# Top-k threshold search in the sparse-attention phase: how the search level is reached as an integer

A Trainium2 kernel in raw Bass, reviewed for correctness before it was run.

## The reference

~~~python
import math
import jax, jax.numpy as jnp
from jax import lax
import numpy as np
D_MODEL = 1024
BATCH = 1
SEQ = 1024
DEPTH = 2
DEC_BATCH = 1
DEC_SEQ = 32
PAST_LEN = 128
CHUNK = 64
N_MIXERS = 2
N_LAYERS_A = (DEPTH + 1) // 2
N_LAYERS_B = DEPTH // 2
A_HEADS = 16
A_HEAD_DIM = D_MODEL // A_HEADS
A_KV_HEADS = 4
A_GROUP = A_HEADS // A_KV_HEADS
IDX_HEADS = 8
IDX_DIM = 64
TOPK_MAX = 256
A_QBLOCK = CHUNK
A_Q_COLS = A_HEADS * A_HEAD_DIM
A_KV_COLS = A_KV_HEADS * A_HEAD_DIM
IDX_Q_COLS = IDX_HEADS * IDX_DIM
A_SPLITS = (A_Q_COLS, A_Q_COLS + A_KV_COLS, A_Q_COLS + 2 * A_KV_COLS,
            A_Q_COLS + 2 * A_KV_COLS + IDX_Q_COLS, A_Q_COLS + 2 * A_KV_COLS + IDX_Q_COLS + IDX_DIM)
A_IN_COLS = A_SPLITS[-1] + IDX_HEADS
IDX_SCALE = IDX_DIM ** -0.5 * IDX_HEADS ** -0.5
B_HEADS = 8
B_HEAD_DIM = D_MODEL // (2 * B_HEADS)
B_QBLOCK = 128
B_IN_COLS = 3 * B_HEADS * 2 * B_HEAD_DIM
D_FF = -(-8 * D_MODEL // (3 * 256)) * 256
PLE_DIM = 256
ALPHA = (2 * DEPTH) ** 0.25
BETA = (8 * DEPTH) ** -0.25
LN_EPS = 1e-5
kernel_name = "dsa_diffattn_deepnorm_streaming_step"
def alibi_slopes(n_heads):
    return jnp.asarray(2.0 ** (-8.0 * np.arange(1, n_heads + 1) / n_heads), dtype=jnp.float32)
def chunk_limit(pos):
    return (pos // CHUNK + 1) * CHUNK
def layer_norm(x, g, b):
    xf = x.astype(jnp.float32)
    mu = jnp.mean(xf, axis=-1, keepdims=True)
    var = jnp.mean(jnp.square(xf - mu), axis=-1, keepdims=True)
    return ((xf - mu) * lax.rsqrt(var + LN_EPS) * g + b).astype(x.dtype)
def rms_norm(x, g):
    xf = x.astype(jnp.float32)
    return xf * lax.rsqrt(jnp.mean(jnp.square(xf), axis=-1, keepdims=True) + LN_EPS) * g
def dsa_project(x, w_in):
    B, T, _ = x.shape
    q, k, v, qi, ki, wi = jnp.split(x @ w_in, list(A_SPLITS), axis=-1)
    q = q.reshape(B, T, A_KV_HEADS, A_GROUP, A_HEAD_DIM)
    k = k.reshape(B, T, A_KV_HEADS, A_HEAD_DIM)
    v = v.reshape(B, T, A_KV_HEADS, A_HEAD_DIM)
    qi = qi.reshape(B, T, IDX_HEADS, IDX_DIM)
    return q, k, v, qi, ki, wi
def dsa_attend(q, qi, wi, q_pos, k, v, ki, n_sel):
    B, T = q.shape[:2]
    L = k.shape[1]
    key_pos = jnp.arange(L, dtype=jnp.int32)
    limit = chunk_limit(q_pos)
    admissible = key_pos[None, :] < limit[:, None]
    dots = jnp.einsum('bthd,bsd->bths', qi, ki, preferred_element_type=jnp.float32)
    score = jnp.einsum('bths,bth->bts', jax.nn.relu(dots), wi.astype(jnp.float32) * IDX_SCALE)
    score = jnp.where(admissible[None], score, -jnp.inf)
    _, sel = lax.top_k(score, n_sel)
    valid = sel < limit[None, :, None]
    gather = jax.vmap(lambda kb, ib: jnp.take(kb, ib, axis=0))
    k_sel = gather(k, sel)
    v_sel = gather(v, sel)
    logits = jnp.einsum('btcgd,btkcd->btcgk', q, k_sel,
                        preferred_element_type=jnp.float32) * (A_HEAD_DIM ** -0.5)
    dist = jnp.abs(q_pos[None, :, None] - sel).astype(jnp.float32)
    slopes = alibi_slopes(A_HEADS).reshape(A_KV_HEADS, A_GROUP)
    logits = logits - slopes[None, None, :, :, None] * dist[:, :, None, None, :]
    logits = jnp.where(valid[:, :, None, None, :], logits, -jnp.inf)
    probs = jax.nn.softmax(logits, axis=-1).astype(v.dtype)
    out = jnp.einsum('btcgk,btkcd->btcgd', probs, v_sel)
    return out.reshape(B, T, A_HEADS * A_HEAD_DIM)
def mixer_a_prompt(x, w_in, w_out, n_sel):
    B, S, _ = x.shape
    q, k, v, qi, ki, wi = dsa_project(x, w_in)
    nb = S // A_QBLOCK
    def to_blocks(t):
        return jnp.moveaxis(t.reshape(B, nb, A_QBLOCK, *t.shape[2:]), 1, 0)
    def body(args):
        qb, qib, wib, blk = args
        q_pos = blk * A_QBLOCK + jnp.arange(A_QBLOCK, dtype=jnp.int32)
        return dsa_attend(qb, qib, wib, q_pos, k, v, ki, n_sel)
    out = lax.map(body, (to_blocks(q), to_blocks(qi), to_blocks(wi), jnp.arange(nb, dtype=jnp.int32)))
    out = jnp.moveaxis(out, 0, 1).reshape(B, S, A_Q_COLS)
    return out @ w_out, k, v, ki
def mixer_a_sample(x, cache_k, cache_v, cache_ki, w_in, w_out, n_sel):
    B, T, _ = x.shape
    P = cache_k.shape[1]
    q, k, v, qi, ki, wi = dsa_project(x, w_in)
    k_all = jnp.concatenate([cache_k, k], axis=1)
    v_all = jnp.concatenate([cache_v, v], axis=1)
    ki_all = jnp.concatenate([cache_ki, ki], axis=1)
    q_pos = P + jnp.arange(T, dtype=jnp.int32)
    out = dsa_attend(q, qi, wi, q_pos, k_all, v_all, ki_all, n_sel)
    return out @ w_out, k, v, ki
def diff_project(x, w_in):
    B, T, _ = x.shape
    q, k, v = jnp.split(x @ w_in, 3, axis=-1)
    q = q.reshape(B, T, B_HEADS, 2, B_HEAD_DIM)
    k = k.reshape(B, T, B_HEADS, 2 * B_HEAD_DIM)
    v = v.reshape(B, T, B_HEADS, 2 * B_HEAD_DIM)
    return q, k, v
def diff_attend(q, q_pos, k, v, lam):
    B, L = k.shape[:2]
    k2 = k.reshape(B, L, B_HEADS, 2, B_HEAD_DIM)
    logits = jnp.einsum('bthmd,bshmd->bhmts', q, k2,
                        preferred_element_type=jnp.float32) * (B_HEAD_DIM ** -0.5)
    key_pos = jnp.arange(L, dtype=jnp.int32)
    dist = jnp.abs(q_pos[:, None] - key_pos[None, :]).astype(jnp.float32)
    slopes = alibi_slopes(B_HEADS)
    logits = logits - slopes[None, :, None, None, None] * dist
    admissible = key_pos[None, :] < chunk_limit(q_pos)[:, None]
    logits = jnp.where(admissible, logits, -jnp.inf)
    probs = jax.nn.softmax(logits, axis=-1)
    attn = probs[:, :, 0] - lam * probs[:, :, 1]
    return jnp.einsum('bhts,bshe->bthe', attn.astype(v.dtype), v)
def diff_lambda(lam_params, lambda_init):
    lp = lam_params.astype(jnp.float32)
    return jnp.exp(jnp.sum(lp[0] * lp[1])) - jnp.exp(jnp.sum(lp[2] * lp[3])) + lambda_init
def diff_finish(out, subln_g, w_out, lambda_init, dtype):
    B, T = out.shape[:2]
    o = rms_norm(out, subln_g) * (1.0 - lambda_init)
    return o.astype(dtype).reshape(B, T, B_HEADS * 2 * B_HEAD_DIM) @ w_out
def mixer_b_prompt(x, w_in, lam_params, subln_g, w_out, lambda_init):
    B, S, _ = x.shape
    q, k, v = diff_project(x, w_in)
    lam = diff_lambda(lam_params, lambda_init)
    nb = S // B_QBLOCK
    qb = jnp.moveaxis(q.reshape(B, nb, B_QBLOCK, B_HEADS, 2, B_HEAD_DIM), 1, 0)
    def body(args):
        qblk, blk = args
        q_pos = blk * B_QBLOCK + jnp.arange(B_QBLOCK, dtype=jnp.int32)
        return diff_attend(qblk, q_pos, k, v, lam)
    out = lax.map(body, (qb, jnp.arange(nb, dtype=jnp.int32)))
    out = jnp.moveaxis(out, 0, 1).reshape(B, S, B_HEADS, 2 * B_HEAD_DIM)
    return diff_finish(out, subln_g, w_out, lambda_init, x.dtype), k, v
def mixer_b_sample(x, cache_k, cache_v, w_in, lam_params, subln_g, w_out, lambda_init):
    B, T, _ = x.shape
    P = cache_k.shape[1]
    q, k, v = diff_project(x, w_in)
    lam = diff_lambda(lam_params, lambda_init)
    k_all = jnp.concatenate([cache_k, k], axis=1)
    v_all = jnp.concatenate([cache_v, v], axis=1)
    q_pos = P + jnp.arange(T, dtype=jnp.int32)
    out = diff_attend(q, q_pos, k_all, v_all, lam)
    return diff_finish(out, subln_g, w_out, lambda_init, x.dtype), k, v
def channel_and_ple(x, p, w13, w2, w_ple, w_gate, g, b):
    gate, up = jnp.split(x @ w13, 2, axis=-1)
    ffn = (jax.nn.silu(gate) * up) @ w2
    ple = jax.nn.sigmoid(x @ w_gate) * (p @ w_ple)
    return layer_norm(ALPHA * x + ffn + ple, g, b)
def setup_inputs(seed: int = 0) -> dict:
    key = jax.random.key(seed)
    ks = jax.random.split(key, 24)
    n = jax.random.normal
    f32 = jnp.float32
    return {
        'x_prompt': n(ks[0], (BATCH, SEQ, D_MODEL), f32),
        'x_sample': n(ks[1], (DEC_BATCH, DEC_SEQ, D_MODEL), f32),
        'cache_a_k': n(ks[2], (N_LAYERS_A, DEC_BATCH, PAST_LEN, A_KV_HEADS, A_HEAD_DIM), f32),
        'cache_a_v': n(ks[3], (N_LAYERS_A, DEC_BATCH, PAST_LEN, A_KV_HEADS, A_HEAD_DIM), f32),
        'cache_a_kidx': n(ks[4], (N_LAYERS_A, DEC_BATCH, PAST_LEN, IDX_DIM), f32),
        'cache_b_k': n(ks[5], (N_LAYERS_B, DEC_BATCH, PAST_LEN, B_HEADS, 2 * B_HEAD_DIM), f32),
        'cache_b_v': n(ks[6], (N_LAYERS_B, DEC_BATCH, PAST_LEN, B_HEADS, 2 * B_HEAD_DIM), f32),
        'p_prompt': n(ks[7], (DEPTH, BATCH, SEQ, PLE_DIM), f32),
        'p_sample': n(ks[8], (DEPTH, DEC_BATCH, DEC_SEQ, PLE_DIM), f32),
        'a_w_in': n(ks[9], (N_LAYERS_A, D_MODEL, A_IN_COLS), f32) * D_MODEL ** -0.5,
        'a_w_out': n(ks[10], (N_LAYERS_A, A_Q_COLS, D_MODEL), f32) * (A_Q_COLS ** -0.5 * BETA),
        'b_w_in': n(ks[11], (N_LAYERS_B, D_MODEL, B_IN_COLS), f32) * D_MODEL ** -0.5,
        'b_lambda': n(ks[12], (N_LAYERS_B, 4, B_HEAD_DIM), f32) * 0.1,
        'b_subln': 1.0 + 0.02 * n(ks[13], (N_LAYERS_B, 2 * B_HEAD_DIM), f32),
        'b_w_out': n(ks[14], (N_LAYERS_B, 2 * B_HEADS * B_HEAD_DIM, D_MODEL), f32) * ((2 * B_HEADS * B_HEAD_DIM) ** -0.5 * BETA),
        'ffn_w13': n(ks[15], (DEPTH, D_MODEL, 2 * D_FF), f32) * D_MODEL ** -0.5,
        'ffn_w2': n(ks[16], (DEPTH, D_FF, D_MODEL), f32) * (D_FF ** -0.5 * BETA),
        'ple_w_proj': n(ks[17], (DEPTH, PLE_DIM, D_MODEL), f32) * (PLE_DIM ** -0.5 * BETA),
        'ple_w_gate': n(ks[18], (DEPTH, D_MODEL, D_MODEL), f32) * D_MODEL ** -0.5,
        'ln_gain': 1.0 + 0.02 * n(ks[19], (DEPTH, 2, D_MODEL), f32),
        'ln_bias': 0.02 * n(ks[20], (DEPTH, 2, D_MODEL), f32),
    }
def reference(x_prompt, x_sample, cache_a_k, cache_a_v, cache_a_kidx, cache_b_k, cache_b_v,
              p_prompt, p_sample, a_w_in, a_w_out, b_w_in, b_lambda, b_subln, b_w_out,
              ffn_w13, ffn_w2, ple_w_proj, ple_w_gate, ln_gain, ln_bias):
    S = x_prompt.shape[1]
    L_sample = cache_a_k.shape[2] + x_sample.shape[1]
    n_sel_prompt = min(TOPK_MAX, S // 4)
    n_sel_sample = min(TOPK_MAX, L_sample // 4)
    yp, ys = x_prompt, x_sample
    a_k_p, a_v_p, a_ki_p, a_k_s, a_v_s, a_ki_s = [], [], [], [], [], []
    b_k_p, b_v_p, b_k_s, b_v_s = [], [], [], []
    for i in range(DEPTH):
        j = i // N_MIXERS
        if i % N_MIXERS == 0:
            mp, kp, vp, kip = mixer_a_prompt(yp, a_w_in[j], a_w_out[j], n_sel_prompt)
            ms, ksm, vsm, kism = mixer_a_sample(ys, cache_a_k[j], cache_a_v[j], cache_a_kidx[j],
                                                a_w_in[j], a_w_out[j], n_sel_sample)
            a_k_p.append(kp); a_v_p.append(vp); a_ki_p.append(kip)
            a_k_s.append(ksm); a_v_s.append(vsm); a_ki_s.append(kism)
        else:
            lambda_init = 0.8 - 0.6 * math.exp(-0.3 * i)
            mp, kp, vp = mixer_b_prompt(yp, b_w_in[j], b_lambda[j], b_subln[j], b_w_out[j], lambda_init)
            ms, ksm, vsm = mixer_b_sample(ys, cache_b_k[j], cache_b_v[j], b_w_in[j], b_lambda[j],
                                          b_subln[j], b_w_out[j], lambda_init)
            b_k_p.append(kp); b_v_p.append(vp)
            b_k_s.append(ksm); b_v_s.append(vsm)
        yp = layer_norm(ALPHA * yp + mp, ln_gain[i, 0], ln_bias[i, 0])
        ys = layer_norm(ALPHA * ys + ms, ln_gain[i, 0], ln_bias[i, 0])
        yp = channel_and_ple(yp, p_prompt[i], ffn_w13[i], ffn_w2[i], ple_w_proj[i], ple_w_gate[i],
                             ln_gain[i, 1], ln_bias[i, 1])
        ys = channel_and_ple(ys, p_sample[i], ffn_w13[i], ffn_w2[i], ple_w_proj[i], ple_w_gate[i],
                             ln_gain[i, 1], ln_bias[i, 1])
    new_a_k_prompt = jnp.stack(a_k_p)
    new_a_v_prompt = jnp.stack(a_v_p)
    new_a_kidx_prompt = jnp.stack(a_ki_p)
    new_b_k_prompt = jnp.stack(b_k_p)
    new_b_v_prompt = jnp.stack(b_v_p)
    new_a_k_sample = jnp.stack(a_k_s)
    new_a_v_sample = jnp.stack(a_v_s)
    new_a_kidx_sample = jnp.stack(a_ki_s)
    new_b_k_sample = jnp.stack(b_k_s)
    new_b_v_sample = jnp.stack(b_v_s)
    return (yp, ys, new_a_k_prompt, new_a_v_prompt, new_a_kidx_prompt, new_b_k_prompt, new_b_v_prompt,
            new_a_k_sample, new_a_v_sample, new_a_kidx_sample, new_b_k_sample, new_b_v_sample)
_drawn_inputs = setup_inputs
def setup_inputs(seed=0):
    import zlib
    import numpy as np
    out = dict(_drawn_inputs(seed))
    spreads = {}
    factors = {}
    for name, (base, spread) in spreads.items():
        noise = np.random.default_rng([zlib.crc32(name.encode()), seed]).standard_normal(out[name].shape)
        drawn = base * np.exp(spread * noise) if base else spread * noise
        out[name] = __import__('jax').numpy.asarray(drawn.astype(out[name].dtype))
    for name, factor in factors.items():
        out[name] = (out[name] * factor).astype(out[name].dtype)
    return out
~~~

## The kernel before

This version read memory that it had not written, or went out of bounds:

~~~text
RuntimeError: Attempt to read data for sbuf tensor level_intA_86 (id: 62) accessed memory that's potentially conflicting with
  - levelA_79 (line 1618, 
~~~

Parts that the change does not touch are left out, as marked.

~~~python
import math
from contextlib import ExitStack
import concourse.bass as bass
from concourse import mybir
ALU = mybir.AluOpType
ACT = mybir.ActivationFunctionType
F32 = mybir.dt.float32
F32R = mybir.dt.float32r
BF16, I16, I32 = mybir.dt.bfloat16, mybir.dt.int16, mybir.dt.int32
P = 128
D = 1024
KC = D // P
SEQ, NEW, PAST = 1024, 32, 128
TOK = SEQ + NEW
PIECES = 3
TP = TOK // PIECES
QT = SEQ // P
SAMPLE = QT
CHUNK = 64
KV = 4
IDXH, IDXD = 8, 64
TOPK, TOPK_SAMPLE = 256, (PAST + NEW) // 4
BH = 8
DFF = 2816
PLE = 256
DEPTH = 2
LIMIT = 99
ALPHA = (2 * DEPTH) ** 0.25
EPS = 1e-5
BIG = 1.0e30
BARRED = -3.0e38
TAKEN = -3.3e38
TAKEN_BELOW = -3.2e38
LOWEST = -3.4e38
TINY = 2.0 ** -126
IDX_SCALE = IDXD ** -0.5 * IDXH ** -0.5
LAMBDA_INIT = 0.8 - 0.6 * math.exp(-0.3)
A_IN = 2120
QI0, KI0 = 1536, 2048
KEYCOLS = TOK + PAST
VBLK = QT + 2
VNEW, VCACHE = QT, QT + 1
# ... lines 43 to 46 left out
def logit_parts(tile):
    if tile == SAMPLE:
        return [(0, P, TOK), (P, NEW, SEQ)]
    L = keys_of(tile)
# ... lines 51 to 66 left out
PLAN = ring_plan()
# ... lines 68 to 186 left out
        act.wait_ge(s_l, 2)
        nc.scalar.activation(lsum[:, 2:4], lsum[:, 0:2], ACT.Exp).then_inc(s_l, 1)
    def vector(v):
        v.sem_inc(s_lo, 4)
        for x in range(8):
            for m in (0, 1):
                head = 4 * (2 * (x // 4) + m) + x % 4
                nc.vector.memset(c.q_scale[64 * m:64 * m + 64, x:x + 1], -0.125 * 2.0 ** ((head + 1) / 2))
        with v.Fori(0, 4) as i:
            for j in (0, 1):
                for bk, (ks, ts), b in places(i, j):
                    v.wait_ge(s_hi, 4 * i + 2 * j + b + 1)
                    nc.vector.tensor_tensor(c.x_lo[:, ks, ts], bank(c, bk).rearrange("p (k t) -> p k t", k=4),
                                            c.x_hi[:, ks, ts].bitcast(F32), ALU.subtract).then_inc(s_lo, 1)
        v.wait_ge(s_hi, 17)
        nc.vector.tensor_tensor(c.x_lo[:, :, SEQ:TOK], bank(c, 4, KC * NEW).rearrange("p (k t) -> p k t", k=KC),
                                c.x_hi[:, :, SEQ:TOK].bitcast(F32), ALU.subtract).then_inc(s_lo, 1)
        v.wait_ge(s_t, 22)
        nc.vector.tensor_copy(c.params[:, :], bank(c, 5, 66)).then_inc(s_lo, 1)
        v.wait_ge(s_lo, 22)
        nc.vector.tensor_scalar(c.rms_gain[:, :], c.params[:, 64:65], 1.0 - LAMBDA_INIT, None,
                                ALU.mult).then_inc(s_lo, 1)
        v.wait_ge(s_c, 6)
        nc.vector.scalar_tensor_tensor(out=c.dist[:, :], in0=c.dist[:, :], scalar=-1.0, in1=c.dist[:, :],
                                       op0=ALU.mult, op1=ALU.max).then_inc(s_lo, 1)
        v.wait_ge(s_par, 80)
        for m in (0, 1):
            nc.vector.tensor_tensor_reduce(lamp[:, :], lam[:, P * m:P * m + 64], lam[:, P * m + 64:P * m + P],
                                           1.0, 0.0, ALU.mult, ALU.add, lsum[:, m:m + 1]).then_inc(s_l, 1)
            v.wait_ge(s_l, m + 1)
        v.wait_ge(s_l, 3)
        nc.vector.tensor_tensor(c.neg_lam[:, :], lsum[:, 3:4], lsum[:, 2:3], ALU.subtract).then_inc(s_l, 1)
        v.wait_ge(s_l, 4)
        nc.vector.tensor_scalar(c.neg_lam[:, :], c.neg_lam[:, :], -LAMBDA_INIT, None, ALU.add).then_inc(s_l, 1)
    return sync, pool, tensor, scalar, vector
A_BLOCKS = {"keys": 19072, "vals": 28544, "v_col": 38944, "rows": 43168, "small": 47264, "shared": 47776}
def index_projection(c):
    nc = c.nc
    base = A_BLOCKS["shared"]
    qi = c.at("qi", [P, 4, TOK], F32, base)
    ki = c.at("ki", [P, KEYCOLS], F32, base + 16896)
    kw_nat = c.at("kiw_nat", [P, 9, 72], F32, base + 21632)
    cache = c.at("kidx_cache", [P, IDXD], F32, base + 24224)
    kw = c.at("kiw", [72, TOK], F32, A_BLOCKS["v_col"])
    c.qi, c.ki = qi, ki
    s_p, s_q, s_k = c.sem("idx_pieces"), c.sem("idx_queries_copied"), c.sem("idx_keys_copied")
    s_kw, s_nt, s_nat = c.sem("kiw_copied"), c.sem("kiw_transposed"), c.sem("kiw_nat_done")
    s_ca, s_out = c.sem("kidx_cache_loaded"), c.sem("kidx_stored")
    w = c.dram["a_w_in"][0].rearrange("(k p) n -> p k n", p=P)
    def sync(sp):
        for u in range(4):
            load_unit(c, sp, "index", 0, u, [(whole, w[:, :, QI0 + P * u:QI0 + P * u + P])], KC)
        load_unit(c, sp, "index", 0, 4, [(lambda t: t[:, :, 0:72], w[:, :, KI0:KI0 + 72])], KC)
        sp.wait_ge(c.phase_over, 3)
        sp.dma_start(cache[:, :], c.dram["cache_a_kidx"][0, 0]).then_inc(s_ca, 16)
        sp.wait_ge(s_nat, 3)
        sp.dma_start(c.dram["new_a_kidx_prompt"][0, 0].rearrange("(t p) d -> p t d", p=P),
                     kw_nat[:, 0:QT, 0:IDXD]).then_inc(s_out, 16)
        sp.dma_start(c.dram["new_a_kidx_sample"][0, 0], kw_nat[0:NEW, QT, 0:IDXD]).then_inc(s_out, 16)
    def pool(g):
        for u in range(5):
            split_unit(c, g, "index", 0, u, KC)
    def tensor(pe):
        for u in range(5):
            s = unit_ready(c, pe, "index", 0, u)
            for t in range(PIECES):
                b = 3 * (u % 2) + t
                if u >= 2:
                    pe.wait_ge(s_q, 3 * (u - 2) + t + 1)
                last = unit_product(c, bank(c, b, TP) if u < 4 else c.psum[0:72, 512 * b:512 * b + TP], s, KC,
                                    c.x_hi, c.x_lo, t, P if u < 4 else 72)
                piece_done(c, last, t, s_p, s)
        pe.wait_ge(s_ca, 16)
        pe.wait_ge(s_q, 12)
        nc.tensor.transpose(c.psum[0:64, 512 * 3:512 * 3 + P], cache[:, :], c.ident[:, :]).then_inc(s_nt, 1)
        pe.wait_ge(s_kw, 3)
        for t in range(9):
            b, at = (6, t) if t < 7 else (7, t - 7)
            q, n = P * t, P if t < QT else NEW
            mm = nc.tensor.transpose(bank(c, b)[0:n, 72 * at:72 * at + 72], kw[:, q:q + n], c.ident[0:72, 0:72])
            if t in (6, 8):
                mm.then_inc(s_nt, 1)
    def scalar(act):
        for u in range(4):
            for t in range(PIECES):
                await_piece(c, act, "index", 0, u, t, s_p, u)
                nc.scalar.activation(qi[:, u, piece(t)], bank(c, 3 * (u % 2) + t, TP), ACT.Copy).then_inc(s_q, 1)
        for t in range(PIECES):
            await_piece(c, act, "index", 0, 4, t, s_p, 4)
            nc.scalar.activation(kw[:, piece(t)], c.psum[0:72, 512 * t:512 * t + TP], ACT.Copy).then_inc(s_kw, 1)
        act.wait_ge(s_nt, 1)
        for m in (0, 1):
            nc.scalar.activation(ki[64 * m:64 * m + 64, TOK:KEYCOLS], c.psum[0:64, 512 * 3:512 * 3 + P],
                                 ACT.Copy).then_inc(s_k, 1)
    def vector(v):
        for t in range(PIECES):
            v.wait_ge(s_kw, t + 1)
            for m in (0, 1):
                nc.vector.tensor_copy(ki[64 * m:64 * m + 64, piece(t)], kw[0:64, piece(t)]).then_inc(s_k, 1)
        v.wait_ge(s_nt, 3)
        nc.vector.tensor_copy(kw_nat[:, 0:7, :], bank(c, 6, 504).rearrange("p (t n) -> p t n", n=72)).then_inc(s_nat, 1)
        nc.vector.tensor_copy(kw_nat[:, 7, :], bank(c, 7, 72)).then_inc(s_nat, 1)
        nc.vector.tensor_copy(kw_nat[0:NEW, 8, :], c.psum[0:NEW, 512 * 7 + 72:512 * 7 + 144]).then_inc(s_nat, 1)
        v.wait_ge(s_nat, 3)
        nc.vector.tensor_scalar(c.idx_w[:, 0:QT, :], kw_nat[:, 0:QT, 64:72], IDX_SCALE, None, ALU.mult).then_inc(s_nat, 1)
        nc.vector.tensor_scalar(c.idx_w[0:NEW, QT, :], kw_nat[0:NEW, QT, 64:72], IDX_SCALE, None,
                                ALU.mult).then_inc(s_nat, 1)
    c.kidx_stored = lambda eng: eng.wait_ge(s_out, 32)
    return sync, pool, tensor, scalar, vector, c.kidx_stored
def mixer_a(c):
    nc = c.nc
    name = "attnA"
    no = c.phase_no
    keys = c.at("keysA", [P, 2, KEYCOLS], F32, A_BLOCKS["keys"])
    vals = c.at("valsA", [P, VBLK, KV, 65], F32, A_BLOCKS["vals"])
    v_col = c.at("v_colA", [P, TOK], F32, A_BLOCKS["v_col"])
    kc_nat = c.at("k_cacheA", [P, 256], F32, A_BLOCKS["v_col"] + 4 * 800)
    o_nat = c.at("o_natA", [P, 2, 2, 2, 64], F32, A_BLOCKS["v_col"])
    k_rows = c.at("k_rowsA", [P, 2, 4, P], F32, A_BLOCKS["rows"])
    tie = c.at("tieA", [P, SEQ], BF16, A_BLOCKS["rows"])
    rank = c.at("rankA", [P, SEQ], I16, A_BLOCKS["rows"] + 2048)
    small = A_BLOCKS["small"]
    def column(nm, dt=F32, n=6):
        nonlocal small
        t = c.at(nm + "A", [P, n], dt, small)
        small += 32
        return t
    count, bound, wanted, sign = column("count"), column("bound"), column("wanted"), column("sign")
    level, missed, level_bits = column("level"), column("missed"), column("level_bits", I32)
    above, top8, lowest, inverse = column("above"), column("top8", n=8), column("lowest", n=6), column("inverse", n=8)
    bits = c.at("level_intA", [P, 6], I32, A_BLOCKS["small"] + 4 * 32)
    assert small <= A_BLOCKS["shared"]
    sh = A_BLOCKS["shared"]
    relu = [c.at(f"relu{j}", [P, SEQ], F32, sh + 24480 + 4096 * j) for j in (0, 1)]
    junk = {t: c.at(f"junk{t}", [P, keys_of(t)], BF16, sh + 2048 * (t - 2)) for t in range(2, QT)}
    prob = c.at("probA", [P, 3, 2, SEQ], F32, sh)
    pt = c.at("ptA", [P, 4, 4, P], F32, sh + 24576)
    queries = c.o_col
    S = lambda n: c.sem(n + "A")
    s_dot, s_relu, s_acc, s_top = c.sem("dots"), c.sem("relu_done"), c.sem("scores_added"), c.sem("top_steps")
    s_level, s_signs, s_flip, s_mask = S("level_set"), S("signs_counted"), S("scores_flipped"), S("mask_steps")
    s_piece, s_drained, s_rt, s_rows = S("pieces"), S("pieces_read"), S("rows_transposed"), S("rows_read")
    s_ones, s_cache, s_kout, s_vout = S("ones_set"), S("cache_loaded"), [S("k_rows_stored0"), S("k_rows_stored1")], S("v_rows_stored")
    s_logit, s_read, s_exp = S("logits"), S("logits_read"), S("exp_done")
    s_tr, s_cpa, s_cpv, s_pv = S("probs_transposed"), S("probsT_act"), S("probsT_dve"), S("outputs")
    s_inv, s_norm, s_ot, s_oe = S("sums_inverted"), S("outputs_scaled"), S("outputs_turned"), S("outputs_read")
    w = c.dram["a_w_in"][0].rearrange("(k p) n -> p k n", p=P)
    UNITS = [("K", 0), ("K", 1), ("V", 0), ("Q", 0), ("V", 1)] + [("Q", n) for n in range(1, 8)]
    ROWS_AFTER = {(1, 0, 2): (0, 0), (1, 1, 2): (0, 1), (1, 2, 2): (0, 2), (2, 0, 2): (1, 0), (2, 1, 0): (1, 1),
                  (2, 1, 2): (1, 2), (3, 0, 2): (2, 0), (3, 1, 2): (2, 1), (3, 2, 2): (2, 2), (5, 0, 2): (4, 0),
                  (5, 1, 2): (4, 1), (5, 2, 2): (4, 2)}
    row_order = list(ROWS_AFTER.values())
    subs = [(n, t, part) for n in range(12) for t in range(PIECES) for part in range(3)]
    pairs = [(t, ch) for t in (7, 6, 5, 4, 3, 2, SAMPLE) for ch in range(4)]
    ON_ACT = (6, 7)
    ON_DVE = (2, 3, 4, 5)
    ranked = list(range(2, QT))
    slope = lambda c2, m, h: 2.0 ** (-(4 * (2 * c2 + m) + h + 1) / 2)
    STEPS = 9 * 8
    def score(t):
        return c.bias[:, bias_at(t):bias_at(t) + keys_of(t)] if t < QT else c.bias[0:NEW, bias_at(t):bias_at(t) + PAST + NEW]
    def dist_of(t):
        at = P * (QT - 1 - t) if t < QT else SEQ - 2 * P
        return c.dist[:, at:at + keys_of(t)] if t < QT else c.dist[0:NEW, at:at + PAST + NEW]
    def height(t):
        return P if t < QT else NEW
    def key_parts(t):
        if t == SAMPLE:
            return [(0, P, TOK), (P, NEW, SEQ)]
        L = keys_of(t)
        return [(a, min(512, L - a), a) for a in range(0, L, 512)]
    def heads(g):
        t, p = divmod(g, 8)
        c2, j, i = p // 4, p // 2 % 2, p % 2
        return t, c2, j, i
    def groups(t):
        b = first_blocks(t)
        return [b[j:j + 4] for j in range(0, len(b), 4)]
    def turns(g):
        gs = groups(g // 8)
        return [(m, j) for m in (0, 1) for j in range(len(gs))]
    turns_before, act_before, dve_before = [0], [0], [0]
    for g in range(STEPS):
        n = len(turns(g))
        turns_before.append(turns_before[-1] + n)
        act_before.append(act_before[-1] + n // 2)
        dve_before.append(dve_before[-1] + n // 2)
    def unit(n):
        return n // 2, n % 2
    def row_tiles(r):
        return (range(0, 4), range(4, 8), (QT,))[r]
    def sync(sp):
        def weights(n):
            kind, x = UNITS[n]
            if kind == "Q":
                c2, h = x // 4, x % 4
                at = 512 * c2 + 64 * h
                parts = [(lambda t: t[:, :, 0:64], w[:, :, at:at + 64]),
                         (lambda t: t[:, :, 64:128], w[:, :, at + 256:at + 320])]
            else:
                at = (1024 if kind == "K" else 1280) + P * x
                parts = [(whole, w[:, :, at:at + P])]
            load_unit(c, sp, name, *unit(n), parts, KC)
        def k_out(x, r):
            k = 3 * x + r
            sp.wait_ge(s_rows, row_order.index((x, r)) + 1)
            cols = slice(2 * x, 2 * x + 2)
            if r < 2:
                dst = c.dram["new_a_k_prompt"][0, 0, 512 * r:512 * r + 512, cols].rearrange("(t p) h d -> p t (h d)", p=P)
                sp.dma_start(dst, k_rows[:, k % 2]).then_inc(s_kout[k % 2], 16)
            else:
                dst = c.dram["new_a_k_sample"][0, 0, :, cols].rearrange("s h d -> s (h d)")
                sp.dma_start(dst, k_rows[0:NEW, k % 2, 0]).then_inc(s_kout[k % 2], 16)
        for n in range(2):
            weights(n)
        sp.wait_ge(c.phase_over, 3 * no)
        sp.dma_start(kc_nat[:, :], c.dram["cache_a_k"][0, 0].rearrange("s h d -> s (h d)")).then_inc(s_cache, 16)
        sp.dma_start(vals[:, VCACHE, :, 0:64], c.dram["cache_a_v"][0, 0]).then_inc(s_cache, 16)
        for n in range(2, 12):
            weights(n)
            if n == 2:
                for r in range(3):
                    k_out(0, r)
            if n == 3:
                for r in range(3):
                    k_out(1, r)
        sp.wait_ge(s_rows, 12)
        for kv in range(KV):
            sp.dma_start(c.dram["new_a_v_prompt"][0, 0].rearrange("(t p) h d -> p t h d", p=P)[:, :, kv, :],
                         vals[:, 0:QT, kv, 0:64]).then_inc(s_vout, 16)
        sp.dma_start(c.dram["new_a_v_sample"][0, 0], vals[0:NEW, VNEW, :, 0:64]).then_inc(s_vout, 16)
        sp.wait_ge(s_vout, 80)
        for j in (0, 1):
            sp.wait_ge(s_kout[j], 48)
    def pool(g):
        for n in range(12):
            split_unit(c, g, name, *unit(n), KC)
    def tensor(pe):
        def dots(i):
            t, ch = pairs[i]
            q, n = P * t, height(t)
            if i >= 1:
                pe.wait_ge(s_relu, 2 * i)
            parts = key_parts(t)
            for a, size, key in parts:
                for m in (0, 1):
                    rows = slice(64 * m, 64 * m + 64)
                    mm = nc.tensor.matmul(c.psum[0:n, 1024 * m + a:1024 * m + a + size], c.qi[rows, ch, q:q + n],
                                          c.ki[rows, key:key + size], start=True, stop=True)
                    if a == parts[-1][0]:
                        mm.then_inc(s_dot, 1)
        def project(n, t, part):
            s = unit_ready(c, pe, name, *unit(n))
            q = 3 * n + t
            if part == 0 and q >= 3:
                pe.wait_ge(s_drained, q - 2)
            o = bank(c, 4 + q % 3, TP)
            terms = [(x, y, k) for k in range(KC) for x, y in ((c.w_hi, c.x_hi), (c.w_hi, c.x_lo), (c.w_lo, c.x_hi))]
            for j in range(8 * part, 8 * part + 8):
                x, y, k = terms[j]
                mm = nc.tensor.matmul(o, x[s][:, k, :], y[:, k, piece(t)], start=(j == 0), stop=(j == 23))
# ... lines 448 to 538 left out
    def scalar(act):
# ... lines 540 to 590 left out
        def take_output(grp):
            t = grp // 4
            c2, j = grp // 2 % 2, grp % 2
            n = height(t)
            act.wait_ge(s_ot, grp + 1)
            src = bank(c, 6 + grp % 2, 2 * P).rearrange("p (m q) -> p m q", m=2)[:, :, 0:n]
            dst = c.o_col[:, 4 * c2:4 * c2 + 4, P * t:P * t + n].rearrange("p (m j) q -> p m j q", j=2)[:, :, j]
            nc.scalar.activation(dst, src, ACT.Copy).then_inc(s_oe, 1)
        for i, (t, ch) in enumerate(pairs):
            n, L = height(t), keys_of(t)
            for m in (0, 1):
                act.wait_ge(s_dot, 2 * i + m + 1)
                if i >= 1:
                    act.wait_ge(s_acc, 2 * i - 1 + m)
                nc.scalar.activation(relu[m][0:n, 0:L], c.psum[0:n, 1024 * m:1024 * m + L], ACT.Relu).then_inc(s_relu, 1)
            after(subs[i])
        left = subs[len(pairs):]
        act.wait_ge(s_acc, 2 * len(pairs))
        act.wait_ge(s_flip, 1)
        for t in ON_ACT:
            nc.scalar.activation(junk[t][:, :], score(t), ACT.Sign,
                                 accum_out=count[:, t - 2:t - 1]).then_inc(s_signs, 1)
        act.wait_ge(s_flip, 2)
        for t in ON_ACT:
            nc.scalar.activation(score(t), score(t), ACT.Copy, scale=sign[:, t - 2:t - 1]).then_inc(s_signs, 1)
        for b in range(31):
            act.wait_ge(s_level, b + 1)
            if b == 0:
                act.wait_ge(s_signs, 4)
            for t in ON_ACT:
                nc.scalar.activation(junk[t][:, :], score(t), ACT.Sign, bias=level[:, t - 2:t - 1],
                                     accum_out=count[:, t - 2:t - 1]).then_inc(s_signs, 1)
            for sub in left[3 * b:3 * b + 3]:
                after(sub)
        for g in range(STEPS + 3):
            n = len(turns(g - 2)) if 2 <= g < STEPS + 2 else 0
            if n:
                copy_turned(g - 2, 0)
            if 1 <= g <= STEPS:
                exps(g - 1, 1)
            if n > 2:
                copy_turned(g - 2, 2)
            if g < STEPS:
                exps(g, 0)
            if g >= 4 and g % 2 == 0:
                take_output((g - 4) // 2)
    def vector(v):
        def rows(n, r):
            kind, x = UNITS[n]
            if kind == "V":
                return
            k, s = row_order.index((n, r)), 3 * x + r
            v.wait_ge(s_rt, k + 1)
            b = bank(c, 7)
            if s >= 2:
                v.wait_ge(s_kout[s % 2], 16 * (s // 2))
            if r < 2:
                nc.vector.tensor_copy(k_rows[:, s % 2], b.rearrange("p (t d) -> p t d", t=4)).then_inc(s_rows, 1)
            else:
                nc.vector.tensor_copy(keys[:, x, TOK:KEYCOLS], b[:, P:2 * P])
                nc.vector.tensor_copy(k_rows[0:NEW, s % 2, 0], b[0:NEW, 0:P]).then_inc(s_rows, 1)
        nc.vector.memset(vals[:, :, :, 64:65], 1.0).then_inc(s_ones, 1)
        for t in (0, 1):
            nc.vector.tensor_copy(score(t), dist_of(t)).then_inc(s_top, 1)
        v.wait_ge(s_top, 2)
        for t in (0, 1):
            nc.vector.memset(score(t)[0:64, keys_of(t) - CHUNK:keys_of(t)], BIG).then_inc(s_top, 1)
        done = 4
        for i, (t, ch) in enumerate(pairs):
            n, L = height(t), keys_of(t)
            for m in (0, 1):
                h = 2 * ch + m
                v.wait_ge(s_relu, 2 * i + m + 1)
                weight = c.idx_w[0:n, t, h:h + 1]
                if h == 0:
                    nc.vector.tensor_scalar(score(t), relu[m][0:n, 0:L], weight, None, ALU.mult).then_inc(s_acc, 1)
                else:
                    v.wait_ge(s_acc, 2 * i + m)
                    nc.vector.scalar_tensor_tensor(out=score(t), in0=relu[m][0:n, 0:L], scalar=weight, in1=score(t),
                                                   op0=ALU.mult, op1=ALU.add).then_inc(s_acc, 1)
            if ch == 3 and t < QT:
                v.wait_ge(s_acc, 2 * i + 2)
                nc.vector.memset(score(t)[0:64, L - CHUNK:L], BARRED).then_inc(s_flip if t == ON_ACT[0] else s_top, 1)
                done += t != ON_ACT[0]
            if subs[i] in ROWS_AFTER:
                rows(*ROWS_AFTER[subs[i]])
        nc.vector.memset(level[:, 0:4], 2.0).then_inc(s_top, 1)
        nc.vector.memset(level[:, 4:6], -2.0).then_inc(s_top, 1)
        done += 2
        v.wait_ge(s_top, done)
        for t in ON_DVE:
            nc.vector.tensor_scalar(junk[t][:, :], score(t), 0.0, 0.0, ALU.is_ge, ALU.add,
                                    accum_out=count[:, t - 2:t - 1]).then_inc(s_top, 1)
        done += 4
        v.wait_ge(s_top, done)
        nc.vector.tensor_scalar(above[:, 0:4], count[:, 0:4], float(TOPK), None, ALU.is_ge).then_inc(s_top, 1)
        v.wait_ge(s_signs, 2)
        for t in ON_ACT:
            nc.vector.tensor_scalar(above[:, t - 2:t - 1], count[:, t - 2:t - 1], float(2 * TOPK - keys_of(t)), None,
                                    ALU.is_ge).then_inc(s_top, 1)
        done += 3
        v.wait_ge(s_top, done)
        nc.vector.tensor_scalar(sign[:, :], above[:, :], 2.0, -1.0, ALU.mult, ALU.add).then_inc(s_flip, 1)
        for t in ranked:
            L, j = keys_of(t), slice(t - 2, t - 1)
            nc.vector.tensor_scalar(wanted[:, j], above[:, j], float(2 * TOPK - 1 - L), float(L - TOPK + 1), ALU.mult,
                                    ALU.add).then_inc(s_top, 1)
            f, o = (2.0, float(L)) if t in ON_ACT else (1.0, 0.0)
            nc.vector.tensor_scalar(bound[:, j], above[:, j], f * (2 * TOPK - 1 - L), f * (L - TOPK + 1) - o, ALU.mult,
                                    ALU.add).then_inc(s_top, 1)
        done += 12
        v.wait_ge(s_flip, 2)
        for t in ON_DVE:
            nc.vector.tensor_scalar(score(t), score(t), sign[:, t - 2:t - 1], None, ALU.mult).then_inc(s_top, 1)
        done += 4
        v.wait_ge(s_top, done)
        v.sem_inc(s_level, 1)
        for b in range(31):
            bit = 30 - b
            for t in ON_DVE:
                nc.vector.tensor_scalar(junk[t][:, :], score(t), level[:, t - 2:t - 1], 0.0, ALU.is_ge,
                                        ALU.add, accum_out=count[:, t - 2:t - 1]).then_inc(s_top, 1)
            done += 4
            v.wait_ge(s_top, done)
            v.wait_ge(s_signs, 4 + 2 * b + 2)
            nc.vector.tensor_tensor(missed[:, :], count[:, :], bound[:, :], ALU.subtract).then_inc(s_top, 1)
            v.wait_ge(s_top, done + 1)
            nc.vector.tensor_scalar(level_bits[:, :], missed[:, :], 0.0, float(2 ** bit), ALU.is_lt,
                                    ALU.mult).then_inc(s_top, 1)
            v.wait_ge(s_top, done + 2)
            nc.vector.scalar_tensor_tensor(out=bits[:, :], in0=level_bits[:, :], scalar=2 ** bit // 2, in1=bits[:, :],
                                           op0=ALU.bitwise_or, op1=ALU.bitwise_xor).then_inc(s_level, 1)
            done += 2
            v.wait_ge(s_level, b + 2)
        nc.vector.tensor_scalar(level[:, 4:6], level[:, 4:6], -1.0, None, ALU.mult).then_inc(s_top, 1)
        v.wait_ge(s_top, done + 1)
        nc.vector.scalar_tensor_tensor(out=level[:, :], in0=level[:, :], scalar=TINY, in1=level[:, :], op0=ALU.is_ge,
                                       op1=ALU.mult).then_inc(s_top, 1)
        v.wait_ge(s_top, done + 2)
        nc.vector.tensor_scalar(above[:, 4:6], level[:, 4:6], 1.25 * 2.0 ** -24, None, ALU.mult).then_inc(s_top, 1)
        v.wait_ge(s_top, done + 3)
        nc.vector.tensor_tensor(above[:, 4:6], above[:, 4:6], level[:, 4:6], ALU.add).then_inc(s_top, 1)
        done += 4
        v.wait_ge(s_top, done)
        for t in ON_ACT:
            nc.vector.tensor_scalar(junk[t][:, :], score(t), above[:, t - 2:t - 1], 0.0, ALU.is_ge,
                                    ALU.add, accum_out=count[:, t - 2:t - 1]).then_inc(s_top, 1)
        done += 2
        v.wait_ge(s_top, done)
        nc.vector.tensor_tensor(missed[:, 4:6], count[:, 4:6], wanted[:, 4:6], ALU.is_ge).then_inc(s_top, 1)
        v.wait_ge(s_top, done + 1)
        nc.vector.tensor_tensor(above[:, 4:6], above[:, 4:6], missed[:, 4:6], ALU.mult).then_inc(s_top, 1)
        v.wait_ge(s_top, done + 2)
        nc.vector.tensor_tensor(level[:, 4:6], above[:, 4:6], level[:, 4:6], ALU.max).then_inc(s_top, 1)
        done += 3
        v.wait_ge(s_top, done)
        for j in (0, 1):
            v.wait_ge(s_kout[j], 48)
        def masking(t):
            L, j = keys_of(t), t - 2
            y = score(t)
            tied, order = tie[:, 0:L], rank[:, 0:L]
            nonlocal masks
            nc.vector.tensor_scalar(y, y, level[:, j:j + 1], sign[:, j:j + 1], ALU.subtract, ALU.mult).then_inc(s_mask, 1)
            masks += 1
            yield
            v.wait_ge(s_mask, masks)
            nc.vector.tensor_scalar(tied, y, 0.0, 0.0, ALU.is_gt, ALU.add, accum_out=count[:, j:j + 1]).then_inc(s_mask, 1)
            masks += 1
            yield
            v.wait_ge(s_mask, masks)
            nc.vector.tensor_scalar(tied, y, 0.0, None, ALU.is_equal).then_inc(s_mask, 1)
            nc.vector.tensor_scalar(count[:, j:j + 1], count[:, j:j + 1], -1.0, float(TOPK), ALU.mult,
                                    ALU.add).then_inc(s_mask, 1)
            masks += 2
            yield
            v.wait_ge(s_mask, masks)
            nc.vector.tensor_tensor_scan(order, tied, tied, 0.0, ALU.bypass, ALU.add).then_inc(s_mask, 1)
            masks += 1
            yield
            v.wait_ge(s_mask, masks)
            nc.vector.scalar_tensor_tensor(out=tied, in0=order, scalar=count[:, j:j + 1], in1=tied, op0=ALU.is_gt,
                                           op1=ALU.mult).then_inc(s_mask, 1)
            masks += 1
            yield
            v.wait_ge(s_mask, masks)
            nc.vector.scalar_tensor_tensor(out=tied, in0=y, scalar=0.0, in1=tied, op0=ALU.is_lt,
                                           op1=ALU.add).then_inc(s_mask, 1)
            masks += 1
            yield
            v.wait_ge(s_mask, masks)
            nc.vector.scalar_tensor_tensor(out=y, in0=tied, scalar=BIG, in1=dist_of(t), op0=ALU.mult,
                                           op1=ALU.add).then_inc(s_mask, 1)
            masks += 1
            yield
        def mask_sample():
            nonlocal masks
            y = score(SAMPLE)
            for r in range(TOPK_SAMPLE // 8):
                v.wait_ge(s_mask, masks)
                nc.vector.max(top8[0:NEW, :], y).then_inc(s_mask, 1)
                v.wait_ge(s_mask, masks + 1)
                nc.vector.match_replace(y, top8[0:NEW, :], y, TAKEN).then_inc(s_mask, 1)
                masks += 2
                yield
            v.wait_ge(s_mask, masks)
            nc.vector.tensor_scalar(y, y, TAKEN_BELOW, BIG, ALU.is_ge, ALU.mult).then_inc(s_mask, 1)
            masks += 1
            v.wait_ge(s_mask, masks)
            nc.vector.tensor_tensor(y, y, dist_of(SAMPLE), ALU.add).then_inc(s_mask, 1)
            masks += 1
            yield
        def read_logits(g, m):
            t, c2, j, i = heads(g)
            L, n, sl = keys_of(t), height(t), g % 3
            v.wait_ge(s_logit, 2 * g + 2)
            nc.vector.tensor_tensor_reduce(prob[0:n, sl, m, 0:L], c.psum[0:n, 1024 * m:1024 * m + L], score(t),
                                           slope(c2, m, 2 * j + i), -LOWEST, ALU.add, ALU.min,
                                           lowest[0:n, 2 * sl + m:2 * sl + m + 1]).then_inc(s_read, 1)
        def copy_turned(g, k):
            t = g // 8
            m, j = turns(g)[k]
            v.wait_ge(s_tr, turns_before[g] + k + 1)
            b = bank(c, 4 + k % 2).rearrange("p (x q) -> p x q", x=4)
            if t == SAMPLE:
                nc.vector.tensor_copy(pt[:, k, 0, 0:NEW], b[:, 0, 0:NEW])
                nc.vector.tensor_copy(pt[0:NEW, k, 1, 0:NEW], b[0:NEW, 1, 0:NEW]).then_inc(s_cpv, 1)
            else:
                e = len(groups(t)[j])
                nc.vector.tensor_copy(pt[:, k, 0:e, :], b[:, 0:e]).then_inc(s_cpv, 1)
        def scale_outputs(grp):
            n = height(grp // 4)
            v.wait_ge(s_pv, turns_before[2 * grp + 2])
            o = bank(c, 6 + grp % 2, 260)[0:n].rearrange("p (x d) -> p x d", x=4)
            inv = inverse[0:n, 4 * (grp % 2):4 * (grp % 2) + 4].rearrange("p (x a) -> p x a", a=1)
            nc.vector.reciprocal(inv, o[:, :, 64:65]).then_inc(s_inv, 1)
            v.wait_ge(s_inv, grp + 1)
            nc.vector.tensor_tensor(o_nat[0:n, grp % 2].rearrange("p m i d -> p (m i) d"), o[:, :, 0:64],
                                    inv.to_broadcast([n, 4, 64]), ALU.mult).then_inc(s_norm, 1)
        masks = 0
        for _ in masking(2):
            pass
        later = None
        for g in range(STEPS + 3):
            if g % 8 == 0 and g < STEPS:
                t = g // 8
                later = masking(t + 3) if t + 3 < QT else mask_sample() if t + 3 == SAMPLE else None
                if t == 0:
                    for _ in masking(3):
                        pass
                if t >= 2:
                    v.wait_ge(s_mask, masks)
            n = len(turns(g - 2)) if 2 <= g < STEPS + 2 else 0
            if g >= 4 and g % 2 == 0:
                scale_outputs((g - 4) // 2)
            if n:
                copy_turned(g - 2, 1)
            if g < STEPS:
                read_logits(g, 0)
            if n > 2:
                copy_turned(g - 2, 3)
# ... lines 852 to 862 left out
def attention_b(c):
# ... lines 864 to 882 left out
    S = lambda n: c.sem(n + "B")
# ... lines 884 to 893 left out
    STEPS = BH * (QT + 1)
    V, K, Q = 0, 1, 2
    MAIN = 6
    ROWS = 7
    FIRST_BANKS = (6, 0, 1, 2, 3, 6, 0, 1, 6)
# ... lines 899 to 1191 left out
def out_projection(c, kind):
# ... lines 1193 to 1200 left out
    S = lambda n: c.sem(n + kind)
# ... lines 1202 to 1367 left out
def ffn(c, layer):
# ... lines 1369 to 1374 left out
    S = lambda n: c.sem(n + tag)
# ... lines 1376 to 1384 left out
    PAIRS = DFF // P // 2
# ... lines 1386 to 1584 left out
INS = ['x_prompt', 'x_sample', 'cache_a_k', 'cache_a_v', 'cache_a_kidx', 'cache_b_k', 'cache_b_v',
       'p_prompt', 'p_sample', 'a_w_in', 'a_w_out', 'b_w_in', 'b_lambda', 'b_subln', 'b_w_out',
       'ffn_w13', 'ffn_w2', 'ple_w_proj', 'ple_w_gate', 'ln_gain', 'ln_bias']
OUTS = [('y_prompt', (1, SEQ, D)), ('y_sample', (1, NEW, D)),
# ... lines 1589 to 1594 left out
def program(nc, drams):
    with ExitStack() as ctx:
# ... lines 1597 to 1599 left out
        c.sem = lambda n: ctx.enter_context(nc.semaphore(n))
        def sb(n, shape, dt=F32):
            return ctx.enter_context(nc.sbuf_tensor(n, shape, dt))
        c.x_rows = c.dram["x_prompt"].rearrange("b t d -> (b t) d")
        c.psum = ctx.enter_context(nc.psum_tensor("psum", [P, 8 * 512], F32))
# ... lines 1605 to 1664 left out
def kernel(**inputs):
# ... lines 1666 to 1671 left out
    for name in INS:
        a = _np.ascontiguousarray(inputs[name])
        arrays[f"in_{name}_dram"] = a
        drams[name] = nc.dram_tensor(f"in_{name}_dram", a.shape, _mybir.dt.from_np(a.dtype), kind="ExternalInput").ap()
    for name, shape in OUTS:
        drams[name] = nc.dram_tensor(f"out_{name}_dram", shape, F32, kind="ExternalOutput").ap()
# ... lines 1678 to 1681 left out
~~~

## The change

The threshold search for prompt tiles 2 to 7 builds the bit pattern of an fp32 level from bit 30 down to bit 0. It toggles bits with an integer or/xor and compares scores against the same word read as a float. The change drops the second SBUF tensor that was laid over the level column and uses an int32 bitcast view of the level tensor for the toggle. Integer update and float comparison then address one tensor, so the simulator sees a single owner of those bytes.

~~~diff
--- before.py
+++ after.py
@@ -313,9 +313,9 @@
         return t
     count, bound, wanted, sign = column("count"), column("bound"), column("wanted"), column("sign")
     level, missed, level_bits = column("level"), column("missed"), column("level_bits", I32)
     above, top8, lowest, inverse = column("above"), column("top8", n=8), column("lowest", n=6), column("inverse", n=8)
-    bits = c.at("level_intA", [P, 6], I32, A_BLOCKS["small"] + 4 * 32)
+    bits = level[:, :].bitcast(I32)
     assert small <= A_BLOCKS["shared"]
     sh = A_BLOCKS["shared"]
     relu = [c.at(f"relu{j}", [P, SEQ], F32, sh + 24480 + 4096 * j) for j in (0, 1)]
     junk = {t: c.at(f"junk{t}", [P, keys_of(t)], BF16, sh + 2048 * (t - 2)) for t in range(2, QT)}
@@ -717,9 +717,9 @@
             v.wait_ge(s_top, done + 1)
             nc.vector.tensor_scalar(level_bits[:, :], missed[:, :], 0.0, float(2 ** bit), ALU.is_lt,
                                     ALU.mult).then_inc(s_top, 1)
             v.wait_ge(s_top, done + 2)
-            nc.vector.scalar_tensor_tensor(out=bits[:, :], in0=level_bits[:, :], scalar=2 ** bit // 2, in1=bits[:, :],
+            nc.vector.scalar_tensor_tensor(out=bits, in0=level_bits[:, :], scalar=2 ** bit // 2, in1=bits,
                                            op0=ALU.bitwise_or, op1=ALU.bitwise_xor).then_inc(s_level, 1)
             done += 2
             v.wait_ge(s_level, b + 2)
         nc.vector.tensor_scalar(level[:, 4:6], level[:, 4:6], -1.0, None, ALU.mult).then_inc(s_top, 1)
~~~

## The check

The check is the build for the chip, then a run in the instruction-level simulator with its race detector on. The run must end, and the outputs must be finite and agree with the reference within bounds. The ways it can end:

A. it passes
B. a data race: two accesses to the same memory (SBUF, PSUM or DRAM) that nothing orders, a PSUM bank conflict among them
C. a semaphore race: a wait that different increments can meet, or an increment or clear that is not ordered with a wait and can change what the wait sees
D. deadlock or hang: instructions wait on each other for ever, whether the build finds the cycle, the simulator stops, or the run times out
E. NaN or inf turns up in an output or on the way
F. wrong values: finite, but they differ from the reference by more than the check allows
G. a read of memory that was never written or still holds another tile's data, or an access out of bounds
H. the build refuses the kernel: no space, an operand or instruction that the hardware rules do not allow, or a check of the builder such as low-precision accumulation
I. the chip stops the program with an error

## The review, before the run

**The view.** `column` advances by 32 bytes, so `level`, the fifth column, sits at `small + 128`, exactly where `level_intA` lay. `level[:, :].bitcast(I32)` keeps shape [P, 6] and element size. The kernel already bitcasts a sliced access pattern (`c.x_hi[:, ks, ts].bitcast(F32)`). Both memsets write all six columns (0:4 and 4:6) before any read, and `v.wait_ge(s_top, done)` covers them. The ownership refusal therefore goes away, and no byte of `level` is read unwritten.

**Toggle arithmetic.** In trip 0, `bit` is 30 and the level is 2.0 (0x40000000) or -2.0 (0xC0000000).
- `level_bits` is 0 or 2^30, which converts exactly to int32.
- OR with 2^29 then XOR keeps or clears bit 30 and sets trial bit 29. In trip 30 the scalar is 0, so no bit is set below bit 0.
- The sign bit is never touched, so the ScalarE columns stay negative as `bias` needs.
- By the Trainium skill's page on DVE scalar operands and raw-bit mode, an immediate in bit-vector mode is a raw 32-bit pattern. The Python int `2 ** bit // 2` must therefore reach the instruction as an integer. No visible line proves that it does.

**Order on `level` and `count`.** ScalarE reads `level` after `act.wait_ge(s_level, b + 1)`. VectorE overwrites it after `v.wait_ge(s_signs, 4 + 2 * b + 2)`. There are 2 first counts, 2 flips and 2 signs per trip, so the value matches exactly. VectorE's own counts are covered by `done += 4` and its wait, and the two short steps by `done + 1` and `done + 2`. `v.wait_ge(s_level, b + 2)` closes each trip, and the last one reaches 32. `s_level` is raised only by VectorE. ScalarE rewrites `count` only after the next level, hence after `missed` has read it.

**Search bounds.** For positive sign the bound is 256 of L. For negative sign it is L-255, at least 129 at L = 384. The 64 barred keys flipped to +3e38 cannot meet that, so the level does not climb to inf. On ScalarE, `bound` becomes 2k-L. An exact single match gives 2k-1-L and is missed, so the level ends one ulp low. The `1.25 * 2.0 ** -24` step moves 0.625 to 1.25 ulp and rounds to the next float. The recount against `wanted` decides between the two, and ties pass.

**Reused memory.**
- `junk` (up to `sh + 12288`) lies over `qi`; all dots are finished once every relu has been consumed.
- `tie` and `rank` lie over `k_rows`; both `s_kout` are waited to 48, three stores each.
- `prob` and `pt` lie over `junk` and `relu`; ScalarE's last junk write is covered by the trip-30 `s_signs` wait.
- Projections left for the search: 108 - 28 = 80, and 31 trips take up to 93.

**Masking.** `(score - level) * sign` gives score minus threshold for both signs. Barred keys stay near -3e38. Each step waits for `masks`, including before `tie` is rewritten for the next tile.

**Least trust.** The mask scheduler sets `later = masking(t + 3)`, which is tile 3 at t = 0. Directly below, `for _ in masking(3)` runs tile 3 to its end. If the omitted tail of the loop also steps `later` during g = 0..7, tile 3 is masked twice. The second pass would compare `BIG`/distance values with the old level, and 128 rows would select wrong keys with finite values. The two lines are adjacent and look deliberate, so a gate in the omitted lines is likelier, but no shown line closes this.

The earlier run stopped in the first trip of this search. Everything up to there ran, and the same instructions built. The later masking and softmax remain unproved by that run.

Chances: A 0.54, B 0.07, C 0.02, D 0.03, E 0.02, F 0.23, G 0.05, H 0.03, I 0.01.
Forecast: A

## The result

The version failed with a data race.

~~~text
RaceCondition: Single-core race (core 0)
READ(bias_55) without proper synchronization with prior op WRITE(bias_55) which is DVE instruction #396, but this READ is only synchronized with DVE instructions through #395.
Prior Instruction I-14708 : DVE TensorScalarPtr wait:S[mask_stepsA]>=15 out=[dt.float32@bias_55_set+768:[[4768, 128], [1, 512]]] in=[dt.bfloat16@tieA_73_set:[[1024, 128], [1, 512]], 1000000000000000000000000000000, dt.float32@dist_56_set+512:[[1024, 128], [1, 512]]] op0=AluOpType.mult reverse0=False op1=AluOpType.add reverse1=False apply_transpose=False is_tensor_scalar_addr=False is_scalar_tensor_tensor=True is_tensor_tensor_scan=False negate_second_output=False  update:S[mask_stepsA]++1
Current Instruction I-14713 : DVE TensorScalarPtr out=[dt.float32@bias_55_set+768:[[4768, 128], [1, 512]]] in=[dt.float32@bias_55_set+768:[[4768, 128], [1, 512]], dt.float32@levelA_79_set+1:[[6, 128], [1, 1]], dt.float32@signA_78_set+1:[[6, 128], [1, 1]]] op0=AluOpType.subtract reverse0=False op1=AluOpType.mult reverse1=False apply_transpose=False is_tensor_scalar_addr=False is_scalar_tensor_tensor=False is_tensor_tensor_scan=False negate_second_output=False  update:S[mask_stepsA]++1
~~~

## The repair

A later version passed the same check. Against the failing version:

~~~diff
--- before.py
+++ after.py
@@ -829,21 +829,18 @@
                                     inv.to_broadcast([n, 4, 64]), ALU.mult).then_inc(s_norm, 1)
         masks = 0
         for _ in masking(2):
             pass
         later = None
         for g in range(STEPS + 3):
             if g % 8 == 0 and g < STEPS:
                 t = g // 8
                 later = masking(t + 3) if t + 3 < QT else mask_sample() if t + 3 == SAMPLE else None
-                if t == 0:
-                    for _ in masking(3):
-                        pass
                 if t >= 2:
                     v.wait_ge(s_mask, masks)
             n = len(turns(g - 2)) if 2 <= g < STEPS + 2 else 0
             if g >= 4 and g % 2 == 0:
                 scale_outputs((g - 4) // 2)
             if n:
                 copy_turned(g - 2, 1)
             if g < STEPS:
                 read_logits(g, 0)
~~~

## Why

**The fault.** Tile 3 is masked twice. At `g == 0`, `t` is 0, so `later = masking(t + 3)` creates a generator for tile 3. Directly below it, `if t == 0:` with `for _ in masking(3):` runs another generator for the same tile to its end. A generator does nothing until it is stepped, so the eager pass runs first. The pass held in `later` begins when that generator is first advanced.

**Counting to the message.** One pass of `masking` for tiles 2 to 7 raises `s_mask` eight times: 1, 1, 2, 1, 1, 1, 1.
- `masking(2)`, before the loop, takes `masks` from 0 to 8.
- The eager `masking(3)` takes it from 8 to 16. Its last instruction waits for 15 and makes the sixteenth increment.

The prior instruction in the message carries `wait:S[mask_stepsA]>=15`. It reads `tieA` and multiplies by 1e30. It adds `dist_56_set+512`, which is `P * (QT - 1 - 3)`, over 512 columns. It writes `bias_55_set+768`, also 512 columns wide. That is the closing `out=y, in0=tied, scalar=BIG` of the eager pass.

The current instruction works in place on the same 512 columns with `levelA_79_set+1` and `signA_78_set+1`, so `j = t - 2 = 1` and the tile is 3. It is the opening `nc.vector.tensor_scalar(y, y, level[:, j:j + 1], sign[:, j:j + 1], ...)` of a second `masking(3)`.

That opening line has no `v.wait_ge(s_mask, masks)` before it; the later steps have one. For tile 3's first pass this is sound, because the sign flip before the search last wrote `score(3)` and VectorE waited on `s_top` for that. For a second pass the last writer is the sixteenth increment, and the latest wait covers only fifteen. The message says the same: written by #396, synchronized through #395. The wait at the loop head cannot help, since `if t >= 2:` skips it at `t == 0`.

**The repair.** It removes `if t == 0:`, `for _ in masking(3):` and `pass`, and changes nothing else. Tile 3 is then masked once, through `later`. Its first step reads scores that the search left and that were already ordered. Tile 3's logits come at `g = 24`, after the wait that fires from `t >= 2`. The removal cures the cause.

An extra wait at the head of `masking` would only silence this report (not run). After the first pass, excluded keys hold about 1e30. In rows with `sign` 1 they would come out above zero in the second pass. Only values below zero or surplus ties are excluded, so those keys would be kept, barred ones among them.

**What has nothing to do with it.** The `bits` view and the toggle that uses it play no part. The double pass already stood in the kernel before. That run stopped at the overlaid `level_intA`, and this one got past it and reached the masking.

**Not settled.** The lines that advance `later` are among those left out, so the exact place of the second pass's first step is not shown. How far the outputs would have differed was not run.

## On a chip

The double masking would give wrong key selection on a chip whatever the timing; this follows from the code's arithmetic and was not run. The missing wait is a real hazard in kind: the Trainium skill's page on VectorE performance modes reports that a read right after a same-engine write can see a stale tail of the tile, and that one intervening Vector instruction removed it. In the printed lines `read_logits(g, 0)` issues one Vector instruction between the two at `g == 0`, so that measurement does not show that the staleness would occur here; it was not run.

## The review in hindsight

The review named the cause and gave it as the place of least trust, but forecast A and put the risk under F.

The step that went wrong is "a gate in the omitted lines is likelier". Nothing printed supported a gate. The visible line `later = masking(t + 3) if t + 3 < QT ...` already assigned tile 3 at `t == 0`, and the same expression serves tiles 4 to 7, so the generator was meant to be advanced. The lines left out could not be read, but the visible lines weighed against a gate.

The second slip is "Each step waits for `masks`". The first `tensor_scalar` in `masking` has no wait. Applying the suspicion to that line would have put it under B rather than F. The eager pass ends on the sixteenth increment, its last wait is for 15, and the loop-head wait starts only at `t >= 2`. A second pass therefore opens on an unordered read of `score(3)`, which the race detector meets before any output is compared.

## What to carry to other kernels

Where work is handed out through generators and also run eagerly, list every place that creates each item and check that each item runs once. For a routine whose first instruction has no wait, write down who must have written its inputs; a second call in place changes that writer. Two Vector instructions still need a wait or an explicit drain between a write and a dependent read, and a wait for n−1 does not cover the n-th increment. When a report of this kind shows a pass doubled by mistake, remove the pass rather than add a wait.
